# A change to a kernel

A Trainium2 kernel in raw Bass. Each change is traced through the code before it is run; then its result is given, and at the end why.

## The inputs

From the reference program:

~~~python
D_MODEL = 1024
BATCH = 1
SEQ = 256
DEPTH = 2
GRID_W = 64
CTX_LEN = 256
N_MIXERS = 3
MOD_CHUNKS = 6
NORM_EPS = 1e-6
SGU_CHUNK = 128
SGU_WIDTH = 2 * D_MODEL
SGU_GROUPS = 8
SGU_GROUP_DIM = SGU_WIDTH // SGU_GROUPS
POOL_WINDOWS = (2, 4, 8, 16)
POOL_WIDTH = D_MODEL
POOL_GROUPS = len(POOL_WINDOWS)
POOL_GROUP_DIM = POOL_WIDTH // POOL_GROUPS
HEAD_DIM = 128
N_Q_HEADS = D_MODEL // HEAD_DIM
N_KV_HEADS = 2
Q_PER_KV = N_Q_HEADS // N_KV_HEADS
AXIS_DIM = HEAD_DIM // 2
ROPE_THETA = 10000.0
ATTN_BLOCK = 128
PEER_HEADS = 8
PEER_KEYS = 128
PEER_EXPERTS = PEER_KEYS * PEER_KEYS
PEER_TOPK = 16
PEER_QDIM = 256
PEER_HALF = PEER_QDIM // 2
PEER_CHUNK = 128
kernel_name = 'hybrid_diffusion_sgu_pool_gqa_peer'
_drawn_inputs = setup_inputs
def setup_inputs(seed: int = 0) -> dict:
    key = jax.random.key(seed)
    ks = iter(jax.random.split(key, 32))
    def nrm(shape, scale):
        return jax.random.normal(next(ks), shape, jnp.float32) * scale
    d = D_MODEL
    n_sgu = len(range(0, DEPTH, N_MIXERS))
    n_pool = len(range(1, DEPTH, N_MIXERS))
    n_attn = len(range(2, DEPTH, N_MIXERS))
    qkv_w = (N_Q_HEADS + 2 * N_KV_HEADS) * HEAD_DIM
    return {
        'x': nrm((BATCH, SEQ, d), 1.0),
        'c': nrm((BATCH, d), 1.0),
        'ctx': nrm((BATCH, CTX_LEN, d), 1.0),
        'c_ctx': nrm((d,), 1.0),
        'ada_w': nrm((DEPTH, d, MOD_CHUNKS * d), 0.5 * d ** -0.5),
        'ada_b': nrm((DEPTH, MOD_CHUNKS * d), 0.02),
        'norm1_g': 1.0 + nrm((DEPTH, d), 0.05),
        'norm2_g': 1.0 + nrm((DEPTH, d), 0.05),
        'sgu_w_in': nrm((n_sgu, d, 2 * SGU_WIDTH), d ** -0.5),
        'sgu_v_gain': 1.0 + nrm((n_sgu, SGU_WIDTH), 0.05),
        'sgu_w_s': nrm((n_sgu, SGU_GROUPS, SGU_CHUNK, SGU_CHUNK), SGU_CHUNK ** -0.5),
        'sgu_b_s': 1.0 + nrm((n_sgu, SGU_GROUPS, SGU_CHUNK), 0.05),
        'sgu_w_out': nrm((n_sgu, SGU_WIDTH, d), SGU_WIDTH ** -0.5),
        'pool_w_in': nrm((n_pool, d, POOL_WIDTH), d ** -0.5),
        'pool_w_grp': nrm((n_pool, POOL_GROUPS, POOL_GROUP_DIM, POOL_GROUP_DIM), POOL_GROUP_DIM ** -0.5),
        'pool_scale': 1.0 + nrm((n_pool, POOL_WIDTH), 0.05),
        'pool_w_out': nrm((n_pool, POOL_WIDTH, d), POOL_WIDTH ** -0.5),
        'attn_w_qkv': nrm((n_attn, d, qkv_w), d ** -0.5),
        'attn_q_gain': 1.0 + nrm((n_attn, HEAD_DIM), 0.05),
        'attn_k_gain': 1.0 + nrm((n_attn, HEAD_DIM), 0.05),
        'attn_w_o': nrm((n_attn, N_Q_HEADS * HEAD_DIM, d), (N_Q_HEADS * HEAD_DIM) ** -0.5),
        'peer_w_q': nrm((DEPTH, d, PEER_HEADS * PEER_QDIM), d ** -0.5),
        'peer_k1': nrm((DEPTH, PEER_HEADS, PEER_KEYS, PEER_HALF), PEER_HALF ** -0.5),
        'peer_k2': nrm((DEPTH, PEER_HEADS, PEER_KEYS, PEER_HALF), PEER_HALF ** -0.5),
        'peer_u': nrm((DEPTH, PEER_EXPERTS, d), d ** -0.5),
        'peer_v': nrm((DEPTH, PEER_EXPERTS, d), PEER_HEADS ** -0.5),
        'final_gain': 1.0 + nrm((d,), 0.05),
    }
def setup_inputs(seed=0):
    import zlib
    import numpy as np
    out = dict(_drawn_inputs(seed))
    spreads = {}
    factors = {'norm2_g': 2.966, 'sgu_v_gain': 4.01, 'sgu_b_s': 4.168, 'pool_scale': 4.04}
    for name, (base, spread) in spreads.items():
        noise = np.random.default_rng([zlib.crc32(name.encode()), seed]).standard_normal(out[name].shape)
        drawn = base * np.exp(spread * noise) if base else spread * noise
        out[name] = __import__('jax').numpy.asarray(drawn.astype(out[name].dtype))
    for name, factor in factors.items():
        out[name] = (out[name] * factor).astype(out[name].dtype)
    return out
~~~

## The kernel

This version passes the check below. Parts that the changes do not touch are left out, as marked.

~~~python
from contextlib import ExitStack
import concourse.bass as bass
import numpy as np
from concourse import mybir
P = 128
D = 1024
KT = D // P
T = 256
TT = T // P
LAYERS = 2
CHUNKS = 6
EPS = 1e-6
SGU_W = 2048
SGU_FT = SGU_W // P
SGU_G = 8
HEADS = 8
KEYS = 128
# ... lines 18 to 22 left out
RAW = 4
# ... lines 24 to 30 left out
STREAM = [("w_v", 0, 16), ("w_u", 0, 16), ("w_out", 0, 16), ("w_q", 0, 16), ("u", 0, EXP_TILES), ("v", 0, EXP_TILES),
          ("p_in", 1, 8), ("p_out", 1, 8), ("w_q", 1, 16), ("u", 1, EXP_TILES), ("v", 1, EXP_TILES)]
BASE = {}
TOTAL = 0
for _name, _layer, _tiles in STREAM:
    BASE[_name, _layer] = TOTAL
    TOTAL += _tiles
def build(nc, xt_d, c_d, ada_d, adab_d, n1_d, n2_d, fg_d, w_in_d, vg_d, ws_d, bs_d, w_out_d, p_in_d, p_grp_d,
          ps_d, p_out_d, w_q_d, k1_d, k2_d, u_d, v_d, out_d):
# ... lines 40 to 43 left out
    stream_dram = {("w_v", 0): w_in_d[SGU_FT:2 * SGU_FT], ("w_u", 0): w_in_d[0:SGU_FT], ("w_out", 0): w_out_d,
                   ("p_in", 1): p_in_d, ("p_out", 1): p_out_d}
    for layer in range(LAYERS):
        stream_dram["w_q", layer] = w_q_d[layer]
        stream_dram["u", layer] = u_d[layer]
        stream_dram["v", layer] = v_d[layer]
    ctx = ExitStack()
    with ctx:
        def sb(name, shape, dt=fp32, at=None):
            return (at or ctx).enter_context(nc.sbuf_tensor(name, shape, dt))
        def sem(name):
            return ctx.enter_context(nc.semaphore(name))
# ... lines 56 to 82 left out
        mod = sb("mod", [P, LAYERS * CHUNKS * KT])
        adab = sb("adab", [P, LAYERS * CHUNKS * KT])
        n1 = sb("n1", [P, LAYERS * KT])
        n2 = sb("n2", [P, LAYERS * KT])
# ... lines 87 to 100 left out
        cond = sb("cond", [P, D])
        selG = sb("selG", [P, T, 2, 2], fp16)
        with ExitStack() as mix:
            UV = sb("UV", [P, 32, T], at=mix)
            gH = sb("gH", [P, SGU_FT, T], f32r, at=mix)
            gL = sb("gL", [P, SGU_FT, T], f32r, at=mix)
            vtok = sb("vtok", [P, TT, SGU_W], at=mix)
            sq = sb("sq", [P, KT, T], at=mix)
            hf = sb("hf", [P, KT, T], at=mix)
            bs = sb("bs", [P, SGU_G, P], at=mix)
            ws = sb("ws", [P, SGU_G, P], at=mix)
            keys = sb("keys", [P, 2, HEADS, KEYS], at=mix)
            Z = sb("Z", [P, KT, PAD + T + PAD], at=mix)
        with ExitStack() as sp_:
            sb("under_spare", [P, 72 * T], at=sp_)
            spare = sb("spare", [P, KT * P], at=sp_)
# ... lines 117 to 129 stand in the diff
        with ExitStack() as ad:
            ada_v = [sb(f"ada_v{x}", [P, D], at=ad) for x in range(4)]
        with ExitStack() as tk:
            sb("under_topk", [P, 80 * T], at=tk)
            S = sb("S", [P, TT, 2 * HEADS, KEYS], at=tk)
            top_v = sb("top_v", [P, TT, 2 * HEADS, TOPK], at=tk)
            top_i = sb("top_i", [P, TT, 2 * HEADS, TOPK], u32, at=tk)
            top_f = sb("top_f", [P, TT, 2 * HEADS, TOPK], bf16, at=tk)
            best = sb("best", [P, TT, HEADS, TOPK], at=tk)
            C = sb("C", [P, HEADS, TOPK * TOPK], at=tk)
            M = sb("M", [P, HK // 2, TOPK], bf16, at=tk)
# ... lines 141 to 147 left out
        with ExitStack() as oo:
            sb("under_otok", [P, 88 * T], at=oo)
            otok = sb("otok", [P, TT, D], at=oo)
        ring = [ctx.enter_context(nc.psum_tensor(f"ring{b}", [P, 512], fp32)) for b in range(BANKS)]
        O = [ctx.enter_context(nc.psum_tensor(f"O{b}", [P, 512], fp32)) for b in range(2)]
        O23 = ctx.enter_context(nc.psum_tensor("O23", [P, D], fp32))
        O += [O23[:, 0:HALF], O23[:, HALF:]]
        s_first = sem("s_first")
        s_bias = sem("s_bias")
        s_x = sem("s_x")
        s_keys = sem("s_keys")
        s_small = sem("s_small")
# ... lines 160 to 165 stand in the diff
        s_sum = sem("s_sum")
        s_query = sem("s_query")
        s_query_sum = sem("s_query_sum")
        s_acc = sem("s_acc")
        s_row = sem("s_row")
        s_cond = sem("s_cond")
        s_filled = sem("s_filled")
        s_shift = sem("s_shift")
        s_raw = [sem(f"s_raw{x}") for x in range(RAW)]
        s_h = sem("s_h")
        s_l0 = sem("s_l0")
# ... lines 177 to 235 left out
        def modcol(layer, chunk, j=0, n=KT):
            at = (layer * CHUNKS + chunk) * KT + j
            return mod[:, at:at + n]
        wsn = sq[:, :, :].rearrange("p a b -> p (a b)").rearrange("p (c n) -> p c n", c=TT)
        MIX_AT = {3: (0, 1), 4: (2, 3), 5: (4, 5), 6: (6, 7), 8: (8, 9), 11: (10, 11), 13: (12, 13), 14: (14, 15)}
        HIGH_AT = {8: (0, 1), 9: (2, 3), 10: (4, 5), 11: (6, 7), 12: (8,), 13: (9, 10), 14: (11,), 15: (12, 13)}
        LOW_AT = {9: (0, 1), 10: (2, 3), 11: (4, 5), 12: (6, 7), 13: (8,), 14: (9, 10), 15: (11,)}
        bias_loads = [(adab[:, :], adab_d), (n1[:, :], n1_d)]
        small_loads = [(n2[:, :], n2_d), (fg[:, :], fg_d), (vg[:, :], vg_d), (ps[:, :], ps_d), (bs[:, :, :], bs_d),
                       (ws[:, :, :], ws_d)]
        BIAS, SMALL = 16 * len(bias_loads), 16 * len(small_loads)
# ... lines 247 to 252 stand in the diff
        BLOCK_GROUPS = 3
        FRONT_RAW = range(3, 12)
        def raw_count(t):
            skipped = sum(x % RAW == t % RAW for x in FRONT_RAW)
            return 16 * (t // RAW + 1) - (16 * skipped if t >= FRONT_RAW.stop else 0)
        BLOCK_TILES = 4 * BLOCK_GROUPS
        V_LO, V_HI = BAND, 124
        W_V, W_U, W_OUT = BASE["w_v", 0], BASE["w_u", 0], BASE["w_out", 0]
        ACT_EVACS = 32
        QUERY_NARROW, QUERY_WIDE = 3, 13
        ACT_PER_LAYER = QUERY_NARROW + EXP_TILES
# ... lines 264 to 271 left out
        for n, us in enumerate(STEP_US):
            clock += us
            while tile < BAND - 4 and FIRST_SUM_US + (tile - NARROW) * TILE_US <= clock:
                SUMS_AFTER.setdefault(n, []).append(tile)
                clock, tile = clock + SUM_US, tile + 1
        SUMS_REST = range(tile, BAND)
        GATE_UNIT = 2.0 ** 14
        HALVES = (0, BASE["p_in", 1] - BASE["u", 0])
        BY_POOL = (BASE["u", 0], BASE["u", 1] - SEARCH)
        WHOLE = (BASE["u", 0] + SEARCH, BASE["u", 1] + SEARCH - (BASE["p_in", 1] - BASE["u", 0] - SEARCH))
        @block.sync
        def _(sp):
            def load(src, base, i, s, first=False):
                if not first:
# ... lines 286 to 299 stand in the diff
                        sp.wait_ge(s_pe, t - RAW + 1)
                    sp.dma_start(raw[t % RAW][:, :], stream_dram["w_v", 0][t]).then_inc(s_raw[t % RAW], 16)
            def load_ada_v(x, k):
                sp.wait_ge(s_acc, KT * x + (ADA_V0 + k - 3))
                sp.dma_start(ada_v[k % 4][:, :], ada_d[ds(KT * x + (ADA_V0 + k), 1)]).then_inc(s_ada[k % 4], 16)
            sp.dma_start(csT[:, :], c_d).then_inc(s_first, 16)
            sp.dma_start(XT[:, :, :], xt_d).then_inc(s_x, 16)
            for g in range(4):
                if g == 0:
                    load_gate(0)
                load_front(4 * g)
                load_front(4 * g + 1)
                load_gate(3 * g + (g == 0))
                load_front(4 * g + 2)
                load_front(4 * g + 3)
# ... lines 315 to 340 stand in the diff
                done = 0
                if name == "w_q":
# ... lines 343 to 348 stand in the diff
                    sp.wait_ge(s_raw[0], raw_count(base))
                    sp.dma_start(spare[:, :], src[4]).then_inc(s_raw[0], 16)
                    for s in range(1, 4):
                        load(src, base, 1, s)
                    done = 8
                if name == "u":
                    with sp.Fori(0, BAND // 4) as i:
                        for s in range(4):
                            load(src, base, i, s)
                    for k in range(KT):
                        for s in range(4):
                            load(src, base, BAND // 4 + k, s)
                        if k == 0:
                            sp.wait_ge(s_sel, layer + 1)
                        load_ada(ada_u, ADA_U[layer] + k)
                    done = BAND + 4 * KT
                if (name, layer) == ("v", 0):
                    with sp.Fori(0, V_LO // 4) as i:
                        for s in range(4):
                            load(src, base, i, s)
                    with sp.Fori(0, (V_HI - V_LO) // 12) as x:
                        for s in range(12):
                            load(src, base, 3 * x + V_LO // 4, s)
# ... lines 372 to 374 left out
                with sp.Fori(done // 4, tiles // 4) as i:
                    for s in range(4):
                        load(src, base, i, s)
            for p in range(4):
                sp.wait_ge(s_hf, p + 1)
                sp.dma_start(out_d[:, 2 * p:2 * p + 2, :], hf[:, 2 * p:2 * p + 2, :]).then_inc(s_out, 16)
            sp.wait_ge(s_out, 64)
        @block.gpsimd
        def _(pool):
            pool.memset(ident[:, :], 0.0).then_inc(s_const, 1)
            pool.memset(mean_w[:, :], 1.0 / D).then_inc(s_const, 1)
# ... lines 386 to 391 left out
            def low_second(base, i, s, n=1, place=None):
                pool.wait_ge(s_h, 4 * i + (base + s + 1))
                nc.gpsimd.tensor_tensor(wL[s % RAW][:, HALF:], (place or raw[s % RAW])[:, HALF:],
                                        wH[s % RAW][:, HALF:].bitcast(fp32), ALU.subtract).then_inc(s_l1, n)
            def low_early(s, n=1):
                pool.wait_ge(s_h, W_OUT + s + 1)
                for at in range(0, D, 2 * P):
# ... lines 399 to 404 left out
            def front_low(t):
                pool.wait_ge(s_h, t + 1)
                for at in (0, HALF):
                    src = front_raw[t - 3] if t in FRONT_RAW else raw[t % RAW]
                    nc.gpsimd.tensor_tensor(wL[t % RAW][:, at:at + HALF], src[:, at:at + HALF],
# ... lines 410 to 414 left out
            for layer in range(LAYERS):
                base, end = (0, BASE["p_in", 1])[layer], BASE["u", layer]
# ... lines 417 to 430 left out
                for t in range(16):
                    low_second(BASE["w_q", layer], 0, t, place=spare if t == 4 else None)
# ... lines 433 to 435 left out
                if layer == 0:
                    pool.wait_ge(s_h, BASE["p_in", 1] + 3)
                    pool.wait_ge(s_acc, ADA_U1)
                    pool.dma_start(UV[:, 0:8, :], p_grp_d).then_inc(s_late, 16)
                    pool.wait_ge(s_pe, BASE["v", 0] + 116)
                    pool.dma_start(keys[:, 0], k1_d[1]).then_inc(s_late, 16)
                    pool.dma_start(keys[:, 1], k2_d[1]).then_inc(s_late, 16)
        @block.scalar
        def _(act):
            def split_high(base, i, s, place=None):
                act.wait_ge(s_raw[s % RAW], 16 * i + raw_count(base + s))
                nc.scalar.activation(wH[s % RAW][:, :], (place or raw[s % RAW])[:, :], ACT.Copy).then_inc(s_h, 1)
            def ahead(base, i, s):
                split_high(base, i, s + 3)
# ... lines 450 to 466 left out
            def gated_high(f, count):
                act.wait_ge(s_gf, count)
# ... lines 469 to 473 left out
            for dst, src in bias_loads:
                act.dma_start(dst, src).then_inc(s_bias, 16)
# ... lines 476 to 487 left out
            def front_h(k):
                act.wait_ge(s_acc, 2 * k + 1)
                nc.scalar.activation(gs[:, 0, k:k + 1], modcol(0, 1, k, 1), ACT.Identity, scale=n1[:, k:k + 1],
                                     bias=adab[:, KT + k:KT + k + 1]).then_inc(s_gain, 1)
                act.wait_ge(s_acc, 2 * k + 2)
# ... lines 493 to 496 left out
            def front_high(t):
                if t in FRONT_RAW:
# ... lines 499 to 501 left out
                    nc.scalar.activation(wH[t % RAW][:, :], front_raw[t - 3][:, :], ACT.Copy).then_inc(s_h, 1)
# ... lines 503 to 514 left out
            for layer in range(LAYERS):
                if layer == 0:
# ... lines 517 to 534 left out
                    for g in range(3):
                        tokens_squared(g)
                        split_high(W_U, 0, g)
                    tokens_out(3)
                    for t in range(16):
                        ahead(W_U, t // 4, t % 4)
# ... lines 541 to 545 left out
                        act.wait_ge(s_pe, W_U + t + 1)
# ... lines 547 to 550 left out
                    ahead(W_OUT, 0, 0)
                    gated_high(15, 16)
                    act.wait_ge(s_small, SMALL)
# ... lines 554 to 556 left out
                    for j in range(KT):
                        for kk in range(2):
                            if 0 < 2 * j + kk < 15:
                                ahead(W_OUT, j // 2, 2 * (j % 2) + kk)
# ... lines 561 to 567 left out
                else:
                    base = BASE["p_in", 1]
# ... lines 570 to 607 left out
                    for j in range(KT):
                        if 1 < j < KT - 1:
                            ahead(base, j // 4, j % 4)
# ... lines 611 to 613 left out
                        if j == 1:
                            ahead(base, 0, 1)
# ... lines 616 to 618 left out
                for t in range(16):
# ... lines 620 to 622 left out
                    else:
                        ahead(BASE["w_q", layer], t // 4, t % 4)
# ... lines 625 to 629 left out
                def experts(lo, hi):
                    with act.Fori(lo // 4, hi // 4) as i:
                        for s in range(4):
                            ahead(BASE["u", layer], i, s)
# ... lines 634 to 639 left out
                def search_experts(lo, hi, first=False):
                    with act.Fori(lo // 4, hi // 4) as i:
                        for s in range(4):
                            if not first or s == 3:
                                act.wait_ge(s_sum, 4 * i + (wide_before(layer, s) - 2))
                            ahead(BASE["u", layer], i, s)
                            if not first or s == 3:
# ... lines 647 to 653 left out
                search_experts(NARROW, NARROW + 4, first=True)
                search_experts(NARROW + 4, 40)
                for t in range(40, 44):
                    ahead(BASE["u", layer], t // 4, t % 4)
# ... lines 658 to 671 left out
                def wide_experts(lo, hi):
                    with act.Fori(lo // 4, hi // 4) as i:
                        for s in range(4):
                            act.wait_ge(s_sum, 4 * i + wide_before(layer, BAND + s))
                            ahead(BASE["u", layer] + BAND, i, s)
# ... lines 677 to 684 left out
                act.wait_ge(s_acc, ADA_U[layer] + KT)
                wide_experts(104 - BAND, BAND - 4)
                def split_gated(i, s, first=False):
                    if not first:
# ... lines 689 to 692 left out
                for s in range(4):
                    if s == 3:
                        act.wait_ge(s_gated, NGRP * (2 * layer + 1))
                        split_gated(0, 0, first=True)
                        split_gated(0, 1, first=True)
                    act.wait_ge(s_sum, wide_before(layer, BAND + 4 * last + s))
                    gelu(last, s - 1)
                    ahead(BASE["u", layer] + BAND, last, s)
# ... lines 701 to 708 left out
                split_gated(0, 2, first=True)
# ... lines 710 to 718 left out
                    split_gated(last, s + 3)
                with act.Fori(last + 1, 31) as i:
                    for s in range(4):
                        ahead_gated(i, s)
                warm_root()
                ahead_gated(31, 0)
                if layer < LAYERS - 1:
                    for s in (1, 2):
                        ahead(base, 31, s)
                act.wait_ge(s_half, layer + 1)
                for tt in range(TT):
# ... lines 730 to 740 stand in the diff
            steps = [0]
            def step(ins):
                steps[0] += 1
                ins.then_inc(s_vstep, 1)
                return steps[0]
            def after(n):
                dve.wait_ge(s_vstep, n)
            def low_first(base, i, s, n=1, place=None):
                width = D if base < W_OUT and base + 4 * i + s < W_OUT else HALF
                dve.wait_ge(s_h, 4 * i + (base + s + 1))
                nc.vector.tensor_tensor(wL[s % RAW][:, 0:width], (place or raw[s % RAW])[:, 0:width],
                                        wH[s % RAW][:, 0:width].bitcast(fp32), ALU.subtract).then_inc(s_l0, n)
# ... lines 753 to 760 left out
            def ahead(base, i, s):
                low_first(base, i, s + 2)
            def ahead_whole(base, i, s):
                low_tile(base, i, s + 2)
            def add_ada(tile, at):
                nc.vector.scalar_tensor_tensor(tile[:, :], tile[:, :], 1.0, cond[:, :], ALU.mult, ALU.mult,
                                               accum_out=mod[:, at:at + 1]).then_inc(s_acc, 1)
            def add_ada_psum(tile, at):
                both = O23[:, :]
                nc.vector.scalar_tensor_tensor(tile[:, :], tile[:, :], 1.0, both, ALU.mult, ALU.mult,
                                               accum_out=mod[:, at:at + 1]).then_inc(s_acc, 1)
# ... lines 772 to 780 stand in the diff
                last = step(nc.vector.tensor_tensor(mod[:, lo:hi], mod[:, lo:hi], adab[:, lo:hi], ALU.add))
                after(last)
                if unit is not None:
                    last = step(nc.vector.tensor_scalar(mod[:, lo:hi], mod[:, lo:hi], unit, None, ALU.mult))
                for m in norms:
                    gain = (n1, n2)[m % 2]
                    last = step(nc.vector.scalar_tensor_tensor(gs[:, m, :], modcol(m // 2, 3 * (m % 2) + 1), 1.0,
                                                               gain[:, m // 2 * KT:m // 2 * KT + KT], ALU.add, ALU.mult))
                after(last)
            def inverse_root(n):
# ... lines 791 to 795 left out
            def low_h(n, k):
                dve.wait_ge(s_hH, KT * n + k + 1)
                nc.vector.scalar_tensor_tensor(hL[:, k, :], sq[:, k, :], modcol(n // 2, 3 * (n % 2), k, 1),
                                               hH[:, k, :].bitcast(fp32), ALU.add, ALU.subtract).then_inc(s_hin, 1)
            def norm(n):
# ... lines 801 to 804 left out
                        ins = nc.vector.scalar_tensor_tensor(hf[:, k, :], XT[:, k, :], fg[:, k:k + 1], O[2][:, 0:T], ALU.mult,
                                                             ALU.mult)
                        if k % 2:
                            ins.then_inc(s_hf, 1)
                    return
                scaled(n, 0)
                scaled(n, 1)
                for k in range(KT):
                    low_h(n, k)
                    if k + 2 < KT:
# ... lines 815 to 820 stand in the diff
            dve.wait_ge(s_const, 5)
            nc.vector.tensor_copy(iota_b[:, :], iota[:, :])
            def window(x):
                return vtok[:, 1, x * T:x * T + T]
            def window_ready(g):
                def ends(row):
                    return row.rearrange("p (b e) -> p b e", e=PAD)[:, 0:T // PAD:T // PAD - 1, :]
                place, hi_t, lo_t = window(0), ends(window(1)), ends(window(2))
                if g == PG - 1:
                    step(nc.vector.tensor_scalar(place[:, 0:P], iota_b[:, :], 0.0, None, ALU.add))
                    after(step(nc.vector.tensor_scalar(place[:, P:T], iota_b[:, :], float(P), None, ALU.add)))
# ... lines 832 to 834 left out
                step(nc.vector.tensor_scalar(hi_t, ends(place), half, float(T), ALU.add, ALU.min))
                after(step(nc.vector.tensor_scalar(lo_t, ends(place), -half, 0.0, ALU.add, ALU.max)))
                after(step(nc.vector.tensor_tensor(hi_t, hi_t, lo_t, ALU.subtract)))
                step(nc.vector.reciprocal(ends(window(3 + g)), hi_t))
            nc.vector.memset(tick[:, 1:2], 0.0).then_inc(s_bank_v, 4)
            nc.vector.memset(tick[:, 2:3], 0.0).then_inc(s_bank_a, 4)
            dve.wait_ge(s_bias, BIAS)
            nc.vector.scalar_tensor_tensor(adab[:, KT:2 * KT], adab[:, KT:2 * KT], 1.0, n1[:, 0:KT], ALU.add, ALU.mult)\
                .then_inc(s_unit, 1)
            dve.wait_ge(s_cond, 2)
            def rooted(k):
                return step(nc.vector.tensor_tensor(sq[:, k, :], XT[:, k, :], O[1][:, 0:T], ALU.mult))
            for k in range(KT):
# ... lines 848 to 860 stand in the diff
                    dve.wait_ge(s_rstd, 1)
                if k < 2:
                    last = rooted(k)
                after(last)
                dve.wait_ge(s_gain, 2 * k + 1)
                nc.vector.tensor_scalar(sq[:, k, :], sq[:, k, :], gs[:, 0, k:k + 1], None, ALU.mult).then_inc(s_xn, 1)
            low_h(0, KT - 1)
# ... lines 868 to 874 stand in the diff
            for layer in range(LAYERS):
                if layer == 0:
                    def gate_tile(f):
                        dve.wait_ge(s_mixed, f + 1)
                        g = f // (SGU_FT // SGU_G)
                        nc.vector.scalar_tensor_tensor(
                            hf[:, f % 8, :].rearrange("p (c t) -> p c t", c=TT),
                            O[f % 4][:, 0:T].rearrange("p (c t) -> p c t", c=TT), vg[:, f:f + 1],
                            bs[:, g:g + 1, :].to_broadcast([P, TT, P]), ALU.mult, ALU.add).then_inc(s_sv, 1)
                    def gate_by(f):
                        dve.wait_ge(s_sv, f + 1)
                        dve.wait_ge(s_bank_a, 4 + SGU_FT + f + 1)
                        nc.vector.tensor_tensor(UV[:, SGU_FT + f, :], hf[:, f % 8, :], UV[:, f, :], ALU.mult)\
                            .then_inc(s_gf, 1)
                    def gated_low(f):
                        dve.wait_ge(s_gH, f + 1)
                        nc.vector.tensor_tensor(gL[:, f, :], UV[:, SGU_FT + f, :], gH[:, f, :].bitcast(fp32),
                                                ALU.subtract).then_inc(s_gL, 1)
# ... lines 893 to 900 stand in the diff
                            nc.vector.tensor_reduce(ssum[:, :], ssq[:, :].rearrange("p (c f) -> p c f", c=TT), AX.X,
                                                    ALU.add).then_inc(s_ssq, 1)
                        if t == 1:
                            dve.wait_ge(s_small, SMALL)
                            dve.wait_ge(s_vstd, 1)
                            after(step(nc.vector.reciprocal(ssum[:, :], vstd[:, :])))
                            for c in range(TT):
                                nc.vector.tensor_scalar(wsn[:, c, :], ws[:, :, :].rearrange("p g t -> p (g t)"),
                                                        ssum[:, c:c + 1], None, ALU.mult).then_inc(s_vn, 1)
                        if t == 10:
# ... lines 911 to 918 left out
                            gated_low(f)
                    gate_by(14)
                    gated_low(12)
                    gate_by(15)
                    gated_low(13)
                    gated_low(14)
                    gated_low(15)
                    dve.wait_ge(s_filled, 2)
                    for j in range(KT):
                        for s in range(2):
# ... lines 929 to 935 stand in the diff
                        dve.wait_ge(s_pe, W_OUT + 4 * (j // 2) + 3 + j % 2)
                        residual(0, 2, j, ring[j % 4]).then_inc(s_bank_v, 1)
                else:
                    base = BASE["p_in", 1]
                    W = PAD + T + PAD
                    step(nc.vector.memset(Z[:, :, 0:PAD], 0.0))
                    after(step(nc.vector.memset(Z[:, :, PAD + T:], 0.0)))
                    lev = [hf[:, :, :].rearrange("p a b -> p (a b)")[:, a * 2 * W:(a + 1) * 2 * W]
                           .rearrange("p (c w) -> p c w", c=2) for a in range(2)]
                    def pooled_low(n):
# ... lines 946 to 966 left out
                    def low_both(t):
                        i, s = t // 4, t % 4
                        low_first(base, i, s)
# ... lines 970 to 973 left out
                    low_first(base, 0, 3)
# ... lines 975 to 990 left out
                    for j in range(KT):
                        if j < KT - 2:
                            low_both(KT + j + 2)
                        else:
                            low_first(base, 4, j - KT + 2)
# ... lines 996 to 1018 left out
                for t in range(16):
                    if t == 2:
                        low_first(BASE["w_q", layer], 0, 4, place=spare)
                    elif 0 < t < 14:
                        ahead(BASE["w_q", layer], t // 4, t % 4)
# ... lines 1024 to 1029 left out
                def topk_step(n):
# ... lines 1031 to 1034 left out
                    elif n < 39:
# ... lines 1036 to 1045 left out
                    elif n == 39:
# ... lines 1047 to 1049 left out
                    elif n == 40:
                        step(nc.vector.tensor_scalar(pos_ab[:, 1], pos[:, :, :, :].rearrange("p t h k -> p t (h k)"), 15, None,
                                                     ALU.bitwise_and))
                    elif n == 41:
# ... lines 1054 to 1058 left out
                    elif n == 42:
# ... lines 1060 to 1062 left out
                    elif n == 43:
                        step(nc.vector.tensor_copy(top_f[:, :, :, :], top_i[:, :, :, :]))
                        after(steps[0])
                    elif n < 68:
# ... lines 1067 to 1075 left out
                        elif part == 1:
# ... lines 1077 to 1095 left out
                def one_hot(i, x, band, first=False):
                    nc.vector.tensor_tensor(oneB[x][:, :, :].rearrange("p t (n two) -> p t n two", two=2),
                                            pairs(iota_b[:, :], KEYS), keys_of_tokens(i, x, 1, KEYS), ALU.is_equal)
                    if layer or band or x or not first:
# ... lines 1100 to 1115 left out
                def gate_step(i, s, band, first=False, last=False):
                    if s == 0:
                        one_hot(i, 0, band, first)
                        if last:
                            times_gates(i, 0, band)
                    if s == 1:
                        if not last:
                            times_gates(i, 0, band)
                        if not first:
# ... lines 1125 to 1171 left out
                for s in range(4):
# ... lines 1173 to 1177 left out
                    gate_step(0, s, 0, first=True)
                for i in range(1, KT + 1):
# ... lines 1180 to 1183 left out
                    ada_tile(ada_u, ADA_U[layer] + i - 1)
# ... lines 1185 to 1210 left out
                for s in range(4):
                    ahead_gated(0, s)
                    gate_step(0, s, 1, first=True)
# ... lines 1214 to 1226 left out
                if layer == 0:
                    for x in range(5):
                        for s in range(12):
                            ahead_gated(3 * x + V_LO // 4 + s // 4, s % 4)
                            if s in ADA_SLOTS:
                                ada_tile(ada_v, ADA_V0 + KT * x + ADA_SLOTS.index(s))
# ... lines 1233 to 1237 left out
                            ahead_gated(i, s)
                for s in range(4):
                    if s < 2:
                        ahead_gated(31, s)
                    elif layer == 0:
                        ahead(base, 31, s)
                if layer == 0:
                    modulations(6, 11, (2, 3))
                dve.wait_ge(s_pe, base + EXP_TILES)
                nc.vector.tensor_copy(otok[:, 0, 512:1024], O[1][:, :]).then_inc(s_oc_v, 1)
                for j in range(KT):
# ... lines 1249 to 1256 stand in the diff
            mm = nc.tensor.matmul
            def tile_product(base, i, s, bank, xH, xL, k0=0, first=True, last=True, pairs=None, whole=None, by_pool=None):
                if whole is not None:
                    pe.wait_ge(s_low, 4 * i + (base - WHOLE[whole] + s + 1))
                if by_pool is not None:
                    pe.wait_ge(s_low_p, 4 * i + (base - BY_POOL[by_pool] + s + 1))
                for k in range(KT):
                    if base == W_OUT and k == 0:
                        pe.wait_ge(s_l1, 4 * i + (base + s + 1))
                    elif whole is None and by_pool is None and base != W_OUT and k % 4 == 0 and (k == 0 or base > W_OUT):
                        pe.wait_ge((s_l0, s_l1)[k // 4], 4 * i + (base - HALVES[base >= BASE["p_in", 1]] + s + 1))
# ... lines 1268 to 1270 left out
                    mm(bank[:, 0:T], a, xH[:, k0 + k, :], start=(first and k == 0), stop=False)
# ... lines 1272 to 1274 left out
            def first_tiles(base, n, emptied, before, count):
# ... lines 1276 to 1282 left out
                def weights(half, tiles):
                    pe.wait_ge((s_l0, s_l1)[half], base - HALVES[base >= BASE["p_in", 1]] + tiles)
                for t in range(count):
                    pe.wait_ge(emptied, before + t + 1)
                for k in range(KT):
# ... lines 1288 to 1292 left out
                    if count > 2 and k > 3:
# ... lines 1294 to 1300 left out
                if count > 2:
# ... lines 1302 to 1305 left out
            def gate_block(g, s, kk):
# ... lines 1307 to 1312 left out
                elif kk == 0:
# ... lines 1314 to 1357 left out
            def group_product(n):
                f = POOL_ORDER[n]
                pe.wait_ge(s_pooled, n // 2 + 1)
                if n in (4, 5):
                    pe.wait_ge(s_bank_v, 4 + KT + n + 3)
                if n > 5:
                    pe.wait_ge(s_gL, SGU_FT + n - 5)
                wg = UV[:, 0:8, :].rearrange("p a b -> p (a b)")
                for kk in range(2):
                    at, k = (2 * f + kk) * P, f // 2 * 2 + kk
                    ins = mm(pool_bank(n)[:, 0:T], wg[:, at:at + P], vtok[:, 0, k * T:k * T + T],
# ... lines 1369 to 1374 stand in the diff
                    pe.wait_ge(s_query_sum, QUERY_WIDE * layer + j - QUERY_NARROW + 1)
                b = j // 4
                if b > 1 and j % 4 == 0:
                    pe.wait_ge(s_scc, 8 * layer + 2 * (b - 1))
                for tt in range(TT):
                    ins = mm(score_bank(b, tt)[:, j % 4 * P:j % 4 * P + P], UV[:, j, tt * P:tt * P + P],
                             keys[:, j % 2, j // 2, :], start=True, stop=True)
                    if j % 4 == 3:
                        ins.then_inc(s_sc, 1)
            pe.wait_ge(s_const, 5)
            pe.wait_ge(s_silu, 1)
# ... lines 1386 to 1396 left out
            for layer in range(LAYERS):
                if layer == 0:
# ... lines 1399 to 1410 left out
                    pe.wait_ge(s_acc, ADA_FRONT)
# ... lines 1412 to 1415 left out
                    for t in range(16):
                        pe.wait_ge(s_bank_a, (6, 8, 10, 12)[t] if t < 4 else 16 + t + 1)
                        tile_product(W_U, t // 4, t % 4, ring[t % 4], hH, hL)
                        for f in MIX_AT.get(t, ()):
                            mix_tile(f)
                    for t in range(2 * KT):
# ... lines 1422 to 1427 left out
                        tile_product(W_OUT, i, s, ring[j % 4], gH, gL, KT * kk, first=(kk == 0), last=(kk == 1),
# ... lines 1429 to 1433 left out
                else:
                    def in_tile(j):
                        pe.wait_ge(s_bank_v, KT + j + 1)
                        tile_product(BASE["p_in", 1], j // 4, j % 4, ring[j % 4], hH, hL)
# ... lines 1438 to 1449 left out
                    first_tiles(BASE["p_in", 1], 2, s_bank_v, KT, 3)
# ... lines 1451 to 1461 left out
                    group_product(5)
                    for j in range(2):
                        pe.wait_ge(s_bank_v, 2 * KT + j + 1)
                        out_blocks(j, 0, 4)
                    group_product(6)
                    group_product(7)
                    for lo in (4, 6):
                        for j in range(2):
                            out_blocks(j, lo, lo + 2)
                    for j in range(2, KT):
# ... lines 1472 to 1479 stand in the diff
                    pe.wait_ge(s_acc, ADA_U0)
                keep_clock(4, O[3])
                mean(n, KT - 1)
                keep_clock(4, O[3])
                spread(n)
                keep_clock(5)
                before = ACT_EVACS + ACT_PER_LAYER * layer + QUERY_NARROW
                def bank_free(t):
                    if t < QUERY_NARROW + 4:
                        pe.wait_ge(s_bank_a, before - QUERY_NARROW + t + 1)
# ... lines 1490 to 1523 left out
                def search_tiles(lo, hi, first=False):
                    with pe.Fori(lo // 4, hi // 4) as i:
                        for s in range(4):
                            if first:
# ... lines 1528 to 1531 left out
                search_tiles(NARROW, NARROW + 4, first=True)
# ... lines 1533 to 1539 left out
                def grid_step(i, s, band, first=False, last=False):
                    if s == 0 and not first:
# ... lines 1542 to 1546 left out
                def banded(i, first=False, last=False):
                    for s in range(4):
                        pe.wait_ge(s_sum, 4 * i + (wide_before(layer, BAND + s) - 3))
                        wide_product(BASE["u", layer] + BAND, i, s, ring[s], s_low, WHOLE[layer])
                        grid_step(i, s, 0, first, last)
                banded(0, first=True)
# ... lines 1553 to 1556 left out
                def values(i, s, first=False, last=False):
                    pe.wait_ge(s_gL2, 4 * i + (layer * EXP_TILES + s + 1))
                    pe.wait_ge(s_low, 4 * i + (base - WHOLE[layer] + s + 1))
                    for half in range(2):
                        high = wH[s][:, half * HALF:half * HALF + HALF]
                        low = wL[s][:, half * HALF:half * HALF + HALF]
                        for tt in range(TT):
# ... lines 1564 to 1566 left out
                            mm(o[:, :], a, high, start=first, stop=False)
# ... lines 1568 to 1572 left out
                for s in range(4):
                    values(0, s, first=(s == 0))
                    if s == 1:
                        pe.wait_ge(s_bank_a, 4 + ACT_EVACS + ACT_PER_LAYER * (layer + 1))
                    grid_step(0, s, 1, first=True)
# ... lines 1578 to 1613 left out
def kernel(**inputs):
# ... lines 1615 to 1621 left out
    arrays = {
        "xt": np.ascontiguousarray(a["x"][0].reshape(T, KT, P).transpose(2, 1, 0)),
        "c": cols(a["c"]),
        "ada": np.ascontiguousarray(a["ada_w"].reshape(LAYERS, D, CHUNKS, KT, P).transpose(0, 2, 3, 4, 1)
                                    .reshape(LAYERS * CHUNKS * KT, P, D)),
# ... lines 1627 to 1634 left out
        "w_out": np.ascontiguousarray(tiles_of(a["sgu_w_out"][0], 2).reshape(KT // 2, 2, 2, P, D)
                                      .transpose(0, 2, 1, 3, 4).reshape(2 * KT, P, D)),
        "p_in": tiles_of(a["pool_w_in"][0], 1)[POOL_ORDER],
# ... lines 1638 to 1640 left out
        "p_out": tiles_of(a["pool_w_out"][0].reshape(KT, P, D)[POOL_ORDER].reshape(D, D), 1),
        "w_q": np.stack([tiles_of(a["peer_w_q"][i], 1) for i in range(LAYERS)]),
        "k1": np.ascontiguousarray(a["peer_k1"].transpose(0, 3, 1, 2)),
        "k2": np.ascontiguousarray(a["peer_k2"].transpose(0, 3, 1, 2)),
        "u": np.ascontiguousarray(a["peer_u"].reshape(LAYERS, EXP_TILES, P, KT, P).transpose(0, 1, 4, 3, 2)
                                  .reshape(LAYERS, EXP_TILES, P, KT * P)),
        "v": a["peer_v"].reshape(LAYERS, EXP_TILES, P, D),
# ... lines 1648 to 1654 left out
    return r.results[0]["out_t"].transpose(2, 1, 0).reshape(1, T, D)
~~~

## The check

Each version is built for the chip and then run in the instruction-level simulator with its race detector on. The run must end, and the outputs must be finite and agree with the reference within bounds. A version can fail by a data race, a semaphore race, a deadlock, NaN or inf, wrong values, a read of memory that it has not written, or a refusal by the build. The simulator fills memory that was never written with NaN and refuses most reads of bytes that still belong to an earlier tile.

## Change 1, to the kernel above

~~~diff
--- before.py
+++ after.py
@@ -117,13 +117,14 @@
         with ExitStack() as ad:
             ada_f = [sb(f"ada_f{x}", [P, D], at=ad) for x in range(16)]
         front_raw = []
-        for under, count in ((64, 4), (88, 2), (100, 3)):
+        for under, count in ((64, 4), (88, 2), (104, 2)):
             with ExitStack() as fr:
                 sb(f"under_front{under}", [P, under * T], at=fr)
                 front_raw += [sb(f"front_raw{under}_{x}", [P, D], at=fr) for x in range(count)]
+        front_raw.append(ada_f[0])
         with ExitStack() as ad:
-            sb("under_ada_m", [P, 112 * T], at=ad)
-            ada_m = [sb(f"ada_m{x}", [P, D], at=ad) for x in range(4)]
+            sb("under_ada_m", [P, 104 * T], at=ad)
+            ada_m = [sb(f"ada_m{x}", [P, D], at=ad) for x in range(6)]
         with ExitStack() as ad:
             sb("under_ada_u", [P, 112 * T], at=ad)
             ada_u = [sb(f"ada_u{x}", [P, D], at=ad) for x in range(2)]
@@ -160,6 +161,7 @@
         s_const = sem("s_const")
         s_silu = sem("s_silu")
         s_ada = [sem(f"s_ada{x}") for x in range(4)]
+        s_gates = [sem(f"s_gates{x}") for x in range(6)]
         s_front = [sem(f"s_front{x}") for x in range(16)]
         s_half = sem("s_half")
         s_hl = sem("s_hl")
@@ -247,6 +249,11 @@
         NORMS = 2 * LAYERS + 1
         ADA_FRONT, ADA_U0, ADA_V0, ADA_U1 = 2 * KT, 5 * KT, 6 * KT, 11 * KT
         ADA_U = (ADA_U0, ADA_U1)
+        U_LOADS = (0, 2, 3, 4, 5, 6, 8, 9, 10, 11, 12, 13)
+        U_ADA = (0, 1, 2, 4, 5, 6, 7, 8)
+        OUT_LOADS = (3, 5, 7, 9, 11, 12)
+        def gate_slot(m):
+            return (m - ADA_FRONT + 2) % 6
         ADA_END = 12 * KT
         ADA_SLOTS = tuple(s for s in range(12) if s % 3 < 2)
         OUT_ADA = (1,) * 12 + (0,) * 4
@@ -286,14 +293,19 @@
                     sp.wait_ge(s_pe, 4 * i + (base + s - 3))
                 tile = src[s] if first else src[ds(4 * i + s, 1)]
                 sp.dma_start(raw[s % RAW][:, :], tile).then_inc(s_raw[s % RAW], 16)
-            def load_ada(place, m, first=False):
-                if not first:
-                    sp.wait_ge(s_acc, m - len(place) + 1)
+            def load_early(m):
+                if m >= ADA_FRONT + 4:
+                    sp.wait_ge(s_acc, m - 6 + 1)
+                sp.dma_start(ada_m[gate_slot(m)][:, :], ada_d[m]).then_inc(s_gates[gate_slot(m)], 16)
+            def load_ada(place, m):
+                sp.wait_ge(s_acc, m - len(place) + 1)
                 sp.dma_start(place[m % len(place)][:, :], ada_d[m]).then_inc(s_ada[m % 4], 16)
             def load_front(n):
                 sp.dma_start(ada_f[n][:, :], ada_d[n // 2 + (KT, 0)[n % 2]]).then_inc(s_front[n], 16)
             def load_gate(t):
                 if t in FRONT_RAW:
+                    if t == FRONT_RAW[-1]:
+                        sp.wait_ge(s_acc, 1)
                     sp.dma_start(front_raw[t - 3][:, :], stream_dram["w_v", 0][t]).then_inc(s_fraw[t - 3], 16)
                 else:
                     if t >= RAW:
@@ -315,26 +327,25 @@
                 if g:
                     load_gate(3 * g + 1)
                 load_gate(3 * g + 2)
-            m = ADA_FRONT
+            for m in range(ADA_FRONT, ADA_FRONT + 4):
+                load_early(m)
+            for dst, src in small_loads:
+                sp.dma_start(dst, src).then_inc(s_small, 16)
             for t in range(BLOCK_TILES, 16):
                 load_gate(t)
-                load_ada(ada_m, m, first=True)
+            m = ADA_FRONT + 4
+            for t in range(2):
+                load_early(m)
                 m += 1
-            load(stream_dram["w_u", 0], W_U, 0, 0)
-            for dst, src in small_loads:
-                sp.dma_start(dst, src).then_inc(s_small, 16)
             for t in range(16):
-                if t:
-                    load(stream_dram["w_u", 0], W_U, t // 4, t % 4)
-                if t < 8 or t > 11:
-                    load_ada(ada_m, m)
+                load(stream_dram["w_u", 0], W_U, t // 4, t % 4)
+                if t in U_LOADS:
+                    load_early(m)
                     m += 1
-            sp.dma_start(keys[:, 0], k1_d[0]).then_inc(s_keys, 16)
-            sp.dma_start(keys[:, 1], k2_d[0]).then_inc(s_keys, 16)
             for t in range(16):
                 load(stream_dram["w_out", 0], W_OUT, t // 4, t % 4)
-                if 4 < t < 13:
-                    load_ada(ada_m, m)
+                if t in OUT_LOADS:
+                    load_early(m)
                     m += 1
             for name, layer, tiles in STREAM[3:]:
                 src, base = stream_dram[name, layer], BASE[name, layer]
@@ -343,6 +354,9 @@
                     for s in range(4):
                         load(src, base, 0, s)
                     if layer == 0:
+                        sp.wait_ge(s_acc, ADA_U0)
+                        sp.dma_start(keys[:, 0], k1_d[0]).then_inc(s_keys, 16)
+                        sp.dma_start(keys[:, 1], k2_d[0]).then_inc(s_keys, 16)
                         sp.wait_ge(s_mixed, SGU_FT)
                     else:
                         sp.wait_ge(s_pooled, PG)
@@ -730,11 +744,11 @@
                     nc.scalar.activation(otok[:, tt, 0:512], O[2 * tt][:, :], ACT.Copy).then_inc(s_oc_a, 1)
                 act.wait_ge(s_pe, base + EXP_TILES)
                 nc.scalar.activation(otok[:, 1, 512:1024], O[3][:, :], ACT.Copy).then_inc(s_oc_a, 1)
-                if layer < LAYERS - 1:
-                    ahead(base, 31, 3)
                 for j in range(KT):
                     act.wait_ge(s_res, KT * layer + j + 1)
                     square(j)
+                if layer < LAYERS - 1:
+                    ahead(base, 31, 3)
                 norm(2 * layer + 2)
         @block.vector
         def _(dve):
@@ -772,9 +786,12 @@
             def ada_front(n):
                 dve.wait_ge(s_front[n], 16)
                 add_ada_psum(ada_f[n], n // 2 + (KT, 0)[n % 2])
-            def ada_tile(place, m, psum=False):
-                dve.wait_ge(s_ada[m % 4], 16 * ((m - ADA_FRONT) // 4 + 1))
-                (add_ada_psum if psum else add_ada)(place[m % len(place)], m)
+            def ada_tile(place, m):
+                dve.wait_ge(s_ada[m % 4], 16 * ((m - ADA_U0) // 4 + 1))
+                add_ada(place[m % len(place)], m)
+            def ada_early(m, psum=False):
+                dve.wait_ge(s_gates[gate_slot(m)], 16 * ((m - ADA_FRONT + 2) // 6 + (gate_slot(m) > 1)))
+                (add_ada_psum if psum else add_ada)(ada_m[gate_slot(m)], m)
             def modulations(lo_chunk, hi_chunk, norms, unit=None):
                 lo, hi = lo_chunk * KT, hi_chunk * KT
                 dve.wait_ge(s_acc, hi)
@@ -815,6 +832,8 @@
                         scaled(n, k + 2)
                     if k == 3 and n % 2:
                         low_first(BASE["w_q", n // 2], 0, 2)
+                    if k == 3 and n == 2:
+                        low_first(BASE["p_in", 1], 0, 2)
             def residual(layer, chunk, j, bank, half=0):
                 return nc.vector.scalar_tensor_tensor(XT[:, j, :], bank[:, half * T:half * T + T],
                                                       modcol(layer, chunk, j, 1), XT[:, j, :], ALU.mult, ALU.add)
@@ -848,13 +867,12 @@
                 ada_front(2 * k)
                 if k == 0:
                     inverse_root(0)
-                elif k == 2:
+                else:
+                    low_h(0, k - 1)
+                if k == 2:
                     for j in range(2, KT):
                         last = rooted(j)
                     nc.vector.memset(tick[:, 0:1], 0.0).then_inc(s_rooted, 1)
-                    low_h(0, 1)
-                else:
-                    low_h(0, k - 1)
                 ada_front(2 * k + 1)
                 if k == 0:
                     dve.wait_ge(s_x, 16)
@@ -868,7 +886,7 @@
             m = ADA_FRONT
             for t in range(BLOCK_TILES, 16):
                 front_low(t)
-                ada_tile(ada_m, m)
+                ada_early(m)
                 m += 1
             low_first(W_U, 0, 0)
             low_first(W_U, 0, 1)
@@ -893,8 +911,8 @@
                     for t in range(16):
                         if t < 14:
                             ahead(W_U, t // 4, t % 4)
-                        if t < 8:
-                            ada_tile(ada_m, m)
+                        if t in U_ADA:
+                            ada_early(m)
                             m += 1
                         if t == 0:
                             dve.wait_ge(s_vc, 8)
@@ -929,7 +947,7 @@
                             if j == KT - 1:
                                 low_first(BASE["w_q", 0], 0, s, 17 if s == 0 else 1)
                             for _ in range(OUT_ADA[2 * j + s]):
-                                ada_tile(ada_m, m, psum=True)
+                                ada_early(m, psum=True)
                                 m += 1
                         if j == KT - 1:
                             modulations(3, 5, (1,))
@@ -1249,8 +1267,6 @@
                     if j % 2 == 0:
                         dve.wait_ge(s_ot, layer * 4 + j // 2 + 1)
                     residual(layer, 5, j, ring[j // 2], j % 2).then_inc(s_res, 1)
-                if layer == 0:
-                    low_first(base, 31, 6)
                 norm(2 * layer + 2)
         @block.tensor
         def _(pe):
@@ -1369,6 +1385,8 @@
                              start=(kk == 0), stop=(kk == 1))
                 ins.then_inc(s_pg, 1)
             def scores(layer, j):
+                if layer == 0 and j == 0:
+                    pe.wait_ge(s_keys, 32)
                 if j < QUERY_NARROW:
                     pe.wait_ge(s_bank_a, 4 + ACT_EVACS + ACT_PER_LAYER * layer + j + 1)
                 else:
@@ -1472,8 +1490,6 @@
                         pe.wait_ge(s_bank_v, 2 * KT + j + 1)
                         tile_product(BASE["p_out", 1], j // 4, j % 4, ring[j % 4], gH, gL)
                         mean(3, j - 2)
-                if layer == 0:
-                    pe.wait_ge(s_keys, 32)
                 n = 2 * layer + 1
                 mean(n, KT - 2)
                 if layer == 0:
~~~

### Trace

1. Hunks, in order.
- Front layout: `front_raw` is `((64, 4), (88, 2), (104, 2))` plus `ada_f[0]`; `ada_m` is six tiles from 104*T.
- New semaphores `s_gates[0..5]`.
- Constants `U_LOADS`, `U_ADA`, `OUT_LOADS`, `gate_slot`.
- SP: `load_early`, `load_ada` without `first`, `s_acc` wait before gate tile 11.
- SP: order of early ada loads, small loads, W_U and W_OUT; key loads leave this place.
- SP w_q, layer 0: key loads behind `s_acc >= ADA_U0`.
- ACT: layer-end `ahead(base, 31, 3)` goes after the squares.
- DVE: `ada_tile` counts from `ADA_U0`; `ada_early` is new.
- DVE `norm`: `low_first(BASE["p_in", 1], 0, 2)` at n == 2, k == 3; the old `low_first(base, 31, 6)` goes.
- DVE front: `low_h(0, 1)` precedes the rooted loop.
- DVE front, U and OUT phases use `ada_early`.
- PE: the `s_keys` wait moves into `scores(0, 0)`.

2. Layout in units of T fp32 (1 KiB a partition): UV 0-32, gH 32-48, gL 48-64, vtok 64-80, sq 80-88, hf 88-96, bs 96-100, ws 100-104, keys 104-112, Z from 112. `ada_f` covers 0-64. `front_raw[0..3]` = 64-80, [4,5] = 88-96, [6,7] = 104-112, [8] = 0-4. That is nine tiles for t = 3..11. `ada_m` slots 0..5 = 104-128, ending where the old four ended, so space does not grow.

3. Does gate tile 11 overwrite `ada_f[0]` too soon? Its only printed reader is `ada_front(0)`, the first `s_acc` increment, and SP has `sp.wait_ge(s_acc, 1)`. `load_front(0)` landed before that add through `s_front[0]`. All sixteen front loads are issued before tile 11 (g = 3 gives 12, 13, gate 9, 14, 15, gates 10, 11), so the wait starves nothing. Later writers of UV[0:4] are U results, which follow PE tile 16; scratch used by the left-out token evacuations is not visible.

4. Do slots 0 and 1 overwrite gate tiles 9 and 10 while these are read? The first loads there are m = 20 (`gate_slot` 6%6 = 0) and 21. Both follow `load_gate(15)` on SP, which waits `s_pe >= 12`. PE finished tile 11 by then, so the high and low splits of 9 and 10 are done. Tiles 16..19 use slots 2..5 at 112-128, free as before. The overlap is ordered.

5. Small loads now precede `load_gate(12)`. bs 96-100 and ws 100-104 have no `front_raw` tile over them now (the old third region was 100-112). n2, fg, vg and ps show no alias. The count is still `SMALL`.

6. `s_gates` values. m = 16: slot 2, 2//6 + 1 = 1, wait 16. m = 20: slot 0, 6//6 + 0 = 1, wait 16. m = 22: slot 2, 8//6 + 1 = 2, wait 32. m = 39: slot 1, 25//6 + 0 = 4, wait 64; the slot's loads are 21, 27, 33, 39, four of them. Reloading waits `s_acc >= m - 5`, after the DVE add of m-6, which itself waited on that semaphore, so two DMAs never share one in flight.

7. Totals: loads 4 + 2 + 12 + 6 = 24 (16..39). Uses 4 + 8 + 12 = 24. They match.

8. Can SP block on `s_acc` for ever in the U phase?
- t = 0, m = 22 needs 17: DVE's use of 16 after `front_low(12)`.
- t = 5, m = 26 needs 21: DVE use of 20 at t = 0, behind low of W_U tile 2, already loaded.
- t = 8, m = 28 needs 23: use of 22 at DVE t = 2, behind W_U tile 4, `s_small` and `s_vstd`, none of which needs a later load as printed.
- t = 9, m = 29 needs 24: use at DVE t = 4, tile 6.
- t = 13, m = 33 needs 28: use of 27 at DVE t = 8, behind tile 10. Mix products up to PE t = 8 need tiles up to 8.
No cycle.

9. OUT phase. t = 3, m = 34 needs 29, the DVE use of 28. Before it DVE needs `gated_low(15)`, hence ACT `gated_high(15, 16)` after `ahead(W_OUT, 0, 0)`, which splits W_OUT tile 3. Does SP stop before loading that tile? No: `load(... W_OUT, 0, 3)` is the line before. `s_filled` has its producer left out. t = 5 needs 30, no residual between. t = 7 needs 31, after residual 0 (`s_pe >= 35`, tiles 0..2). t = 11 needs 33, after residual 1 (36). t = 12 needs 34. These run through.

10. Keys now overlap slots 0 and 1. SP waits `s_acc >= 40`, after the last early add, then loads. The add of 39 is at j = 5, s = 1, after residual 4 (`s_pe >= 43`, W_OUT tiles 0..10), all loaded. PE reads keys in `scores`, whose first call waits 32; SP issues both loads before its own `s_mixed` wait. A first call other than j = 0 would escape, but the call order is left out and nothing suggests it.

11. `s_ada` now serves 40..95 only: m = 40, slot 0, wait 16; m = 48, slot 0, wait 48, the third load there; m = 88 gives 16*13. `load_ada_v` uses k % 4, equal to m % 4 as 48 and 8x divide by 4. First `load_ada(ada_u, 40)` waits 39. Consistent.

12. DVE front: does `low_h(0, 1)` before the `s_rooted` signal deadlock? It waits `s_hH >= 2`. That ACT result needs `s_xn` of k = 1 (published in the previous iteration) and `s_acc` 3 and 4. If PE waits `s_rooted` for O[1], ACT could depend on PE only by a split reusing a wH slot (tile 4 on), and that needs PE tile 0. The passing order let `front_h(1)` proceed; an `s_rooted` wait on ACT before hH[1] would be in left-out lines. The rooted loop still ends in `after(last)` before its results are scaled.

13. Layer end. Old low: `s_h >= base + 124 + 7` = p_in + 3, slot 2. New call: `s_h >= BASE["p_in", 1] + 3`, slot 2, half width, the same `s_l0` increment. ACT produces that split after its squares and before its `norm(2)`, so DVE at k = 3 finds it done or coming. Next in the `s_l0` sequence is `low_first(base, 0, 3)`, after the norm, so the count order holds. Pool's `s_h >= p_in + 3` wait merely passes later; ACT's squares wait on DVE residuals and PE transposes, and no printed line makes these need Pool. PE `first_tiles` wants `s_l0` for tile 2, and DVE in the norm waits on ACT, so no ring closes.

14. Weighing: no step reached a fault. The riskiest new access is the m = 20 load into 104-108, where gate tile 9 lived; it is closed by `load_gate(15)` waiting `s_pe >= 12` ahead of it on SP. Next are the keys over slots 0 and 1, closed by `sp.wait_ge(s_acc, ADA_U0)`. What remains is in left-out lines: token scratch over UV[0:4], the waiters of `s_rooted`, and `s_filled`. The forecast is that the version passes.

Verdict before the run: it passes the check (chance of passing: 85 in 100).

### Result

The version passed the check. It also gave the right result on a Trainium2 chip.

## Why change 1 passed

A near version failed with a data race:

~~~text
RaceCondition: Single-core race (core 0)
WRITE(ws) without proper synchronization with prior op WRITE(front_raw100_0) that updates s_fraw6 to 16, but this WRITE only waited on s_fraw6 >= 0. Both are SDMA packets (numbered per (queue, engine) ring, over the whole run, in the order their producers registered them): prior is packets on HWDGE queue of SP (qSPDynamicHW) engines 0,1,2,3,4,5,6,7,8,9,10,11,12,13,14,15 (#25 on engine 0); current is packets on HWDGE queue of SP (qSPDynamicHW) engines 0,1,2,3,4,5,6,7,8,9,10,11,12,13,14,15 (#39 on engine 0): same ring (engine 0), but no packet from #25 up to (not including) #39 carries DMB or WB [cut]
[cut]
~~~

From that version to this one (the hunks that bear on the fault; 3 others are left out):

~~~diff
--- before.py
+++ after.py
@@ -118,11 +118,12 @@
             ada_f = [sb(f"ada_f{x}", [P, D], at=ad) for x in range(16)]
         front_raw = []
-        for under, count in ((64, 4), (88, 2), (100, 3)):
+        for under, count in ((64, 4), (88, 2), (104, 2)):
             with ExitStack() as fr:
                 sb(f"under_front{under}", [P, under * T], at=fr)
                 front_raw += [sb(f"front_raw{under}_{x}", [P, D], at=fr) for x in range(count)]
+        front_raw.append(ada_f[0])
         with ExitStack() as ad:
-            sb("under_ada_m", [P, 100 * T], at=ad)
-            ada_m = [sb(f"ada_m{x}", [P, D], at=ad) for x in range(7)]
+            sb("under_ada_m", [P, 104 * T], at=ad)
+            ada_m = [sb(f"ada_m{x}", [P, D], at=ad) for x in range(6)]
         with ExitStack() as ad:
             sb("under_ada_u", [P, 112 * T], at=ad)
@@ -295,5 +296,5 @@
             def load_early(m):
                 if m >= ADA_FRONT + 4:
-                    sp.wait_ge(s_acc, m - 7 + 1)
+                    sp.wait_ge(s_acc, m - 6 + 1)
                 sp.dma_start(ada_m[gate_slot(m)][:, :], ada_d[m]).then_inc(s_gates[gate_slot(m)], 16)
             def load_ada(place, m):
@@ -304,4 +305,6 @@
             def load_gate(t):
                 if t in FRONT_RAW:
+                    if t == FRONT_RAW[-1]:
+                        sp.wait_ge(s_acc, 1)
                     sp.dma_start(front_raw[t - 3][:, :], stream_dram["w_v", 0][t]).then_inc(s_fraw[t - 3], 16)
                 else:
~~~

The riskiest spot is the early small loads. SP now issues `for dst, src in small_loads:` straight after `load_early(16..19)`, before `load_gate(12)` and its `s_pe` wait. They write bs at 96*T to 100*T and ws at 100*T to 104*T.

In the near version, `(100, 3)` put `front_raw100_0`, the tile for gate tile 9, on exactly the ws bytes. SP had waited for neither its landing (`s_fraw6 >= 0`) nor its readers. The message says that both writes share a ring without a barrier between them. The Trainium skill's DMA page agrees: two DMAs on one queue are unordered, and only the completion semaphore orders them.

Here `(104, 2)` moves gate tiles 9 and 10 to 104*T to 112*T, and `front_raw.append(ada_f[0])` puts tile 11 at 0 to 4*T, so no gate tile lies under bs or ws. Tile 11 is guarded by `sp.wait_ge(s_acc, 1)`, after DVE's add on `ada_f[0]`.

The early ada tiles also start at 104*T. The first to land on tile 9 is m = 20, after `load_gate(15)` has waited `s_pe >= 12`. By the near diff, seven slots from 100*T would also have put one slot of early ada tiles on ws; the near `gate_slot` is not printed and the message does not reach that. In the kernel before the change the small loads came after those `s_pe` waits.

The trace in hindsight. The forecast was right. Step 5 decided it: no `front_raw` tile lies over bs or ws now, with the old third region recounted as 100 to 112. It did not spell out that the small loads have no wait of their own, so the layout alone keeps them safe. Steps 3 and 4 close the two new overlaps of gate tiles.

The recounts hold: 24 loads and 24 uses, 64 for m = 39, 208 for m = 88, `s_pe` 35, 36 and 43.

Step 12 rests on a guess about who waits for `s_rooted`. Steps 3, 9 and 10 lean on left-out lines: scratch over UV[0:4], `s_filled`, and the order of the `scores` calls. The passing run settles these for the simulator; the correct chip result is separate evidence.

To carry over. When a DMA is issued earlier on its queue, map the destination in bytes against every aliased tile and find a completion wait for each one still in flight. Being later on the same ring is no order between two writes; either a wait or a disjoint layout must separate them.
